# A change to a kernel

A Trainium2 kernel in Tile. Each change is traced through the code before it is run; then its result is given, and at the end why.

## The inputs

From the reference program:

~~~python
D_MODEL = 1024
BATCH = 1
SEQ = 1024
DEPTH = 2
N_MIXERS = 2
RMS_EPS = 1e-6
LN_EPS = 1e-5
GMLP_EXPAND = 2
GMLP_WIDTH = GMLP_EXPAND * D_MODEL
GMLP_CHUNK = 128
GMLP_GROUPS = 8
GMLP_GROUP_WIDTH = GMLP_WIDTH // GMLP_GROUPS
HEAD_DIM = 64
HEADS_PER_GROUP = D_MODEL // HEAD_DIM
DILATED_GROUPS = ((128, 1), (512, 4), (2048, 16))
N_DIL_GROUPS = len(DILATED_GROUPS)
ATTN_WIDTH = HEADS_PER_GROUP * HEAD_DIM
ATTN_BLOCK = 128
ROPE_THETA = 10000.0
N_A_LAYERS = (DEPTH + 1) // 2
N_B_LAYERS = DEPTH // 2
kernel_name = "hybrid_gmlp_dilated_attn_trunk"
_drawn_inputs = setup_inputs
def setup_inputs(seed: int = 0) -> dict:
    key = jax.random.key(seed)
    ks = jax.random.split(key, 12)
    D = D_MODEL
    x = jax.random.normal(ks[0], (BATCH, SEQ, D), jnp.float32)
    norm_pre = 1.0 + 0.05 * jax.random.normal(ks[1], (DEPTH, D), jnp.float32)
    norm_post = 1.0 + 0.05 * jax.random.normal(ks[2], (DEPTH, D), jnp.float32)
    a_w_in = jax.random.normal(ks[3], (N_A_LAYERS, D, 3 * GMLP_WIDTH), jnp.float32) * D ** -0.5
    a_ln_g = 1.0 + 0.05 * jax.random.normal(ks[4], (N_A_LAYERS, GMLP_WIDTH), jnp.float32)
    a_ln_b = 0.02 * jax.random.normal(ks[5], (N_A_LAYERS, GMLP_WIDTH), jnp.float32)
    a_w_s = jax.random.normal(ks[6], (N_A_LAYERS, GMLP_GROUPS, GMLP_CHUNK, GMLP_CHUNK), jnp.float32) * GMLP_CHUNK ** -0.5
    a_b_s = 1.0 + 0.1 * jax.random.normal(ks[7], (N_A_LAYERS, GMLP_GROUPS, GMLP_CHUNK), jnp.float32)
    a_w_out = jax.random.normal(ks[8], (N_A_LAYERS, GMLP_WIDTH, D), jnp.float32) * GMLP_WIDTH ** -0.5
    b_w_in = jax.random.normal(ks[9], (N_B_LAYERS, D, N_DIL_GROUPS * 3 * ATTN_WIDTH + ATTN_WIDTH), jnp.float32) * D ** -0.5
    b_w_out = jax.random.normal(ks[10], (N_B_LAYERS, ATTN_WIDTH, D), jnp.float32) * ATTN_WIDTH ** -0.5
    return {"x": x, "norm_pre": norm_pre, "norm_post": norm_post,
            "a_w_in": a_w_in, "a_ln_g": a_ln_g, "a_ln_b": a_ln_b, "a_w_s": a_w_s,
            "a_b_s": a_b_s, "a_w_out": a_w_out, "b_w_in": b_w_in, "b_w_out": b_w_out}
def setup_inputs(seed=0):
    import zlib
    import numpy as np
    out = dict(_drawn_inputs(seed))
    spreads = {}
    factors = {'a_ln_b': 5.168}
    for name, (base, spread) in spreads.items():
        noise = np.random.default_rng([zlib.crc32(name.encode()), seed]).standard_normal(out[name].shape)
        drawn = base * np.exp(spread * noise) if base else spread * noise
        out[name] = __import__('jax').numpy.asarray(drawn.astype(out[name].dtype))
    for name, factor in factors.items():
        out[name] = (out[name] * factor).astype(out[name].dtype)
    return out
~~~

## The kernel

This version passes the check below.

~~~python
from collections import deque
from contextlib import ExitStack
from itertools import chain
import concourse.bass as bass
import concourse.tile as tile
from concourse import mybir
from concourse._compat import with_exitstack
from concourse.masks import make_identity
F32 = mybir.dt.float32
F32R = mybir.dt.float32r
AF = mybir.ActivationFunctionType
ALU = mybir.AluOpType
P = 128
T = 1024
D = 1024
NT = T // P
NK = D // P
GW = 2048
NG = 8
HD = 64
RATE = 0.125
WAIT = 16
SOON = 300
SLOW = 4
RATE2 = 1.0
RATE3 = 0.16
RMS_EPS = 1e-6
LN_EPS = 1e-5
@with_exitstack
def trunk_kernel(
    ctx: ExitStack,
    tc: tile.TileContext,
    x: bass.AP,
    gpre: bass.AP,
    gpost: bass.AP,
    wv: bass.AP,
    wuz: bass.AP,
    lng: bass.AP,
    lnb: bass.AP,
    wst: bass.AP,
    bsp: bass.AP,
    woa: bass.AP,
    wb: bass.AP,
    wob: bass.AP,
    cosd: bass.AP,
    sind: bass.AP,
    maskd: bass.AP,
    mask2d: bass.AP,
    out: bass.AP,
):
    nc = tc.nc
    const = ctx.enter_context(tc.tile_pool(name="const", bufs=1))
    hpool = ctx.enter_context(tc.tile_pool(name="hpool", bufs=1))
    wp = ctx.enter_context(tc.tile_pool(name="wp", bufs=1))
    dram = ctx.enter_context(tc.tile_pool(name="dram", bufs=1, space=bass.MemoryType.DRAM))
    ps = ctx.enter_context(tc.tile_pool(name="ps", bufs=1, space=bass.MemoryType.PSUM))
    ident = const.tile([P, P], F32, name="ident")
    make_identity(nc, ident)
    nhalf = const.tile([P, 8], F32, name="nhalf")
    nc.vector.memset(nhalf, -0.5)
    x1d = dram.tile([T, D], F32, name="x1d")
    vd = [dram.tile([T, 256], F32, name=f"vd{g}") for g in range(NG)]
    yad = [dram.tile([P, T], F32, name=f"yad{c}") for c in range(16)]
    ybd = [dram.tile([P, T], F32, name=f"ybd{c}") for c in range(6)]
    od = [[[dram.tile([P, T], F32, name=f"od{q}_{pr}_{g}") for g in range(3)] for pr in range(2)] for q in range(4)]
    sd = [[dram.tile([T, 12], F32, name=f"sd{q}_{pr}") for pr in range(2)] for q in range(4)]
    wd = [[dram.tile([3, 2, T], F32, name=f"wd{q}_{pr}") for pr in range(2)] for q in range(4)]
    PSB = {"mm": 3, "s": 2, "t": 2, "o": 1}
    def psum(tag, shape, name):
        return ps.tile(shape, F32, tag=tag, bufs=PSB[tag], name=name)
    def mm3(pso, l_hi, l_lo, r_hi, r_lo, start, stop, chained=False):
        nc.tensor.matmul(out=pso, lhsT=l_hi, rhs=r_hi, start=start, stop=False, skip_group_check=chained)
        nc.tensor.matmul(out=pso, lhsT=l_hi, rhs=r_lo, start=False, stop=False, skip_group_check=chained)
        nc.tensor.matmul(out=pso, lhsT=l_lo, rhs=r_hi, start=False, stop=stop, skip_group_check=chained)
    def add(out, a, b, eng=None):
        (eng or nc.vector).tensor_tensor(out=out, in0=a, in1=b, op=ALU.add)
    def sub(out, a, b, eng=None):
        (eng or nc.vector).tensor_tensor(out=out, in0=a, in1=b, op=ALU.subtract)
    def mul(out, a, b, eng=None):
        (eng or nc.vector).tensor_tensor(out=out, in0=a, in1=b, op=ALU.mult)
    def split(hi, lo, src, lo_eng=None):
        nc.scalar.copy(out=hi, in_=src)
        sub(lo, src, hi.bitcast(F32), lo_eng)
    def rstd_of(pool, sq, name, given=None):
        ms = pool.tile([P, 1], F32, tag="ms", name=f"ms_{name}", bufs=4) if pool else given[:, 0:1]
        add(ms, sq[:, 0:1], sq[:, 1:2])
        nc.vector.tensor_scalar(out=ms, in0=ms, scalar1=1.0 / D, scalar2=RMS_EPS, op0=ALU.mult, op1=ALU.add)
        r = pool.tile([P, 1], F32, tag="rstd", name=f"rstd_{name}", bufs=4) if pool else given[:, 1:2]
        nc.gpsimd.tensor_tensor(out=r, in0=ms, in1=nhalf[:, 0:1], op=ALU.pow)
        return r
    def squares(pool, sq, dh, src, name, junk=None):
        if junk is None:
            junk = pool.tile([P, 512], F32, tag="junk", bufs=1, name=f"jk_{name}_{dh}")
        nc.scalar.activation(out=junk, in_=src, func=AF.Square, accum_out=sq[:, dh:dh + 1])
    def new_ops(name, which=range(1, 8), ops=None):
        his, los = ops or ({}, {})
        for i in which:
            his[i] = hpool.tile([P, 4, 512], F32R, tag=f"ohi{i}", name=f"{name}_hi{i}")
            los[i] = hpool.tile([P, 4, 512], F32R, tag=f"olo{i}", name=f"{name}_lo{i}")
        return his, los
    flip = [0]
    def put_op(ops, i, a, t, name):
        flip[0] ^= 1
        pt = psum("s" if flip[0] else "t", [P, 4, P], f"pt_{name}_{i}")
        for j in range(4):
            nc.tensor.transpose(out=pt[:, j, :], in_=a[:, j * P:(j + 1) * P], identity=ident)
        split(ops[0][i][:, :, t * P:(t + 1) * P], ops[1][i][:, :, t * P:(t + 1) * P], pt)
    def put_top(ops, h0, t, name):
        put_op(ops, 1, h0[:, 0:512], t, name)
        put_op(ops, 2, h0[:, 512:1024], t, name)
    def put_rest(pool, ops, h0, h1, t, name, first):
        a11, a12, a21, a22 = h0[:, 0:512], h0[:, 512:1024], h1[:, 0:512], h1[:, 512:1024]
        s1 = pool.tile([P, 512], F32, tag="sums", bufs=2, name=f"sums_{name}")
        add(s1, a21, a22)
        sub(a21, a11, a21, first)
        sub(a11, s1, a11, nc.gpsimd)
        sub(a12, a12, a11, nc.gpsimd)
        for i, a in ((4, a22), (5, s1), (7, a21), (6, a11), (3, a12)):
            put_op(ops, i, a, t, name)
    HALVES = (slice(0, 512), slice(512, 1024))
    def norm_rows(pool, h, xt, gb, name):
        sq = pool.tile([P, 2], F32, tag="sqn", name=f"sqn_{name}", bufs=4)
        for dh in range(2):
            squares(pool, sq, dh, xt[:, HALVES[dh]], name)
        r = rstd_of(pool, sq, name)
        for hs_ in HALVES:
            nc.vector.scalar_tensor_tensor(out=h[:, hs_], in0=xt[:, hs_], scalar=r, in1=gb[:, hs_], op0=ALU.mult, op1=ALU.mult)
    def wtile(pool, tag, shape, dt, name):
        return pool.tile(shape, dt, tag=tag, bufs=WBUF[id(pool)][tag], name=name)
    WBUF = {id(wp): {"wraw": 5, "wt": 3, "whi": 4, "wlo": 4}}
    class Right:
        def __init__(self, pool, src, shape, name):
            self.pool, self.src, self.shape, self.name = pool, src, shape, name
            self.b, self.raws, self.ops = {}, {}, {}
        def load(self):
            for j in (0, 2, 1, 3):
                self.b[j] = wtile(self.pool, "wraw", self.shape, F32, f"wb{j}_{self.name}")
                nc.sync.dma_start(out=self.b[j], in_=self.src(j))
        def only(self, i):
            j = {1: 0, 2: 2}[i]
            self.raws = {i: wtile(self.pool, "wraw", self.shape, F32, f"we{j}_{self.name}")}
            nc.sync.dma_start(out=self.raws[i], in_=self.src(j))
            self.get(i)
        def sums(self):
            b11, b12, b21, b22 = (self.b[j] for j in range(4))
            t1, t2, t4 = (wtile(self.pool, "wt", self.shape, F32, f"wt{j}_{self.name}") for j in (1, 2, 4))
            sub(t1, b12, b11, nc.gpsimd)
            sub(t2, b22, t1, nc.gpsimd)
            sub(b12, b22, b12, nc.gpsimd)
            sub(t4, b21, t2, nc.gpsimd)
            self.raws = {1: b11, 6: t2, 2: b21, 7: b12, 5: t1, 4: t4, 3: b22}
        def get(self, i):
            hi = wtile(self.pool, "whi", self.shape, F32R, f"whi{i}_{self.name}")
            lo = wtile(self.pool, "wlo", self.shape, F32R, f"wlo{i}_{self.name}")
            split(hi, lo, self.raws[i])
            self.ops[i] = (hi, lo)
    class Chunk:
        def __init__(self, name, tags, new, rights, product, consume, out=lambda th, ct: None, done=None, hooks=None):
            self.name, self.tags, self.new, self.rights = name, tags, new, rights
            self.product, self.consume, self.out, self.done = product, consume, out, done
            self.hooks = hooks or {}
            self.J = range(len(tags) // 3)
            self.loaded, self.ready = False, set()
        def load(self):
            if not self.loaded:
                self.loaded = True
                for w in self.rights:
                    w.load()
                for w in self.rights:
                    w.sums()
        def early(self, i):
            self.ready.add(i)
            for w in self.rights:
                w.only(i)
        def prep(self, i):
            if i not in self.ready:
                self.load()
                self.ready.add(i)
                for w in self.rights:
                    w.get(i)
        def banks(self, n):
            k = len(self.J)
            return [psum(t, [P, 512], f"p{n}{j}_{self.name}") for j, t in enumerate(self.tags[n * k:n * k + k])]
        def news(self, nm):
            return [self.new(f"{nm}_{j}_{self.name}") for j in self.J]
        def each(self, f, *lists):
            for j in self.J:
                f(*(x[j] for x in lists))
        def copied(self, nm, p):
            c = self.news(nm)
            self.each(lambda o, a: nc.scalar.copy(out=o, in_=a), c, p)
            return c
        def run(self, i):
            if i == 1:
                self.pb = self.banks(0)
            elif i == 2:
                self.pa = self.banks(1)
            elif i == 5:
                self.pc = self.banks(2)
            p = self.pa if i == 2 else self.pc if i in (5, 3) else self.pb
            yield from self.product(self, i, p, i in (1, 2, 5))
            if i == 1:
                self.s1 = self.copied("s1", p)
            elif i == 2:
                c = self.out(0, 0) or self.s1
                self.each(add, c, p, self.s1)
                self.consume(0, 0, c)
            elif i == 6:
                self.x1 = self.copied("x1", p)
            elif i == 7:
                x2 = self.copied("x2", p)
                c = self.out(1, 1) or x2
                self.each(add, c, self.pc, x2)
                self.consume(1, 1, c)
            elif i == 4:
                c = self.out(1, 0)
                if c:
                    self.each(lambda o, a: nc.scalar.copy(out=o, in_=a), c, p)
                self.consume(1, 0, c or p)
            elif i == 3:
                c = self.out(0, 1) or self.x1
                self.each(add, c, p, self.x1)
                self.consume(0, 1, c)
                if self.done:
                    self.done()
            if i in self.hooks:
                self.hooks[i]()
    def in_turn(chunks, early=False, banks=5):
        out, n = [], 0
        if early:
            a, b = chunks[:2]
            out = [(a, 1), (a, 2), (b, 1), (b, 2), (a, 6), (a, 5), (a, 7), (b, 6), (a, 4)]
            out += [(a, 3), (b, 5), (b, 7)] if banks == 3 else [(b, 5), (a, 3), (b, 7)]
            n = 2
        for c, last in zip(chunks[n:], [chunks[n - 1] if n else None, *chunks[n:]]):
            if banks == 3:
                out += [(c, 1), (last, 4), (last, 3), (c, 6), (c, 2), (c, 5), (c, 7)]
            else:
                out += [(c, 1), (last, 4), (c, 2), (last, 3), (c, 6), (c, 5), (c, 7)]
        out += [(chunks[-1], 4), (chunks[-1], 3)]
        return [(c, i) for c, i in out if c]
    def pipeline(tasks, ahead, then=()):
        full = [*tasks, *then]
        at = 0
        for n, (c, i) in enumerate(tasks):
            while at < min(len(full), n + ahead + 1):
                full[at][0].prep(full[at][1])
                at += 1
            for d, _ in full[at:at + 2]:
                d.load()
            yield from c.run(i)
    def proj_t(src, ops, new, name, consume, tags=("mm",) * 3, **more):
        w = Right(wp, lambda j: src[:, j], [P, 4, P], name)
        def product(chunk, i, pp, first):
            whi, wlo = w.ops[i]
            for k in range(4):
                mm3(pp[0], whi[:, k, :], wlo[:, k, :], ops[0][i][:, k, :], ops[1][i][:, k, :], first and k == 0, k == 3, True)
                yield
        if "out" in more:
            out = more.pop("out")
            more["out"] = lambda th, ct: [out(th, ct)]
        return Chunk(name, tags, new, [w], product, lambda th, ct, a: consume(th, ct, a[0]), **more)
    def run(gen):
        for _ in gen:
            pass
    actx = ExitStack()
    stp = actx.enter_context(tc.tile_pool(name="stp", bufs=1, reuse_waits="tile"))
    stats = stp.tile([P, NT, NG, 6], F32, name="stats")
    mv = stp.tile([P, NT, 2], F32, name="mv")
    lrs = stp.tile([P, NT], F32, name="lrs")
    lms = stp.tile([P, NT], F32, name="lms")
    aops = new_ops("a", (1, 2))
    with ExitStack() as vctx:
        vp = vctx.enter_context(tc.tile_pool(name="vp", bufs=1, reuse_waits="tile"))
        WBUF[id(vp)] = {"wraw": 4, "wt": 3, "whi": 3, "wlo": 3}
        sp = vctx.enter_context(tc.tile_pool(name="sp", bufs=1, reuse_waits="tile"))
        gb = sp.tile([P, D], F32, name="gb")
        row = {}
        a11 = sp.tile([P, 4, 512], F32, name="a11")
        def stand_in(tag, name):
            return hpool.tile([P, 4, 512], F32, tag=tag, name=name)
        a12, a21, a22 = stand_in("olo3", "a12"), stand_in("olo7", "a21"), stand_in("ohi3", "a22")
        kept = [[a11, a12], [a21, a22]]
        squared = stand_in("ohi6", "squared")
        def newv(n):
            return vp.tile([P, 512], F32, tag="vu", bufs=11, name=f"v_{n}")
        def fast(out, a, b, op):
            nc.vector.scalar_tensor_tensor(out=out, in0=a, scalar=1.0, in1=b, op0=ALU.mult, op1=op)
        def load_row(t):
            row[t] = sp.tile([P, D], F32, tag="row", bufs=4, name=f"row{t}")
            nc.sync.dma_start(out=row[t], in_=x[t * P:(t + 1) * P, :])
        def norm_row(t):
            sq = sp.tile([P, 2], F32, tag="sq", bufs=4, name=f"sqa_{t}")
            junk = squared[:, t % 2 * 2:t % 2 * 2 + 2, :].rearrange("p a b -> p (a b)")
            nc.scalar.activation(out=junk, in_=row[t], func=AF.Square, accum_out=sq[:, 0:1])
            nc.vector.tensor_scalar(out=sq[:, 0:1], in0=sq[:, 0:1], scalar1=1.0 / D, scalar2=RMS_EPS, op0=ALU.mult, op1=ALU.add)
            nc.gpsimd.tensor_tensor(out=sq[:, 1:2], in0=sq[:, 0:1], in1=nhalf[:, 0:1], op=ALU.pow)
            for hs_ in HALVES:
                nc.vector.scalar_tensor_tensor(out=row[t][:, hs_], in0=row[t][:, hs_], scalar=sq[:, 1:2], in1=gb[:, hs_], op0=ALU.mult, op1=ALU.mult)
        def turn_row(t):
            th, ts = t // 4, slice(t % 4 * P, t % 4 * P + P)
            for ch in range(2):
                pt = psum("t", [P, 4, P], f"pta_{t}_{ch}")
                for j in range(4):
                    nc.tensor.transpose(out=pt[:, j, :], in_=row[t][:, (4 * ch + j) * P:(4 * ch + j + 1) * P], identity=ident)
                if th == 0:
                    hi, lo = (aops[n][1 + ch][:, :, ts] for n in range(2))
                    nc.scalar.copy(out=hi, in_=pt)
                    fast(lo, pt, hi.bitcast(F32), ALU.subtract)
                nc.scalar.copy(out=kept[th][ch][:, :, ts], in_=pt)
        def put(i, src, eng=None):
            new_ops("a", (i,), aops)
            for j in range(4):
                hi, lo = aops[0][i][:, j, :], aops[1][i][:, j, :]
                nc.scalar.copy(out=hi, in_=src[:, j, :])
                if eng:
                    sub(lo, src[:, j, :], hi.bitcast(F32), eng)
                else:
                    fast(lo, src[:, j, :], hi.bitcast(F32), ALU.subtract)
        def v_weights(cv):
            return [Right(pool, lambda j, kh=kh: wv[cv, kh, :, j], [P, 2, 256], f"v{cv}{kh}") for kh, pool in enumerate((wp, vp))]
        def v_chunk(cv):
            wk = v_weights(cv)
            def product(chunk, i, pp, first):
                for j in range(2):
                    for jj in range(2):
                        ts = slice((2 * j + jj) * P, (2 * j + jj + 1) * P)
                        for k in range(4):
                            whi, wlo = wk[k // 2].ops[i]
                            mm3(pp[j][:, jj * 256:jj * 256 + 256], aops[0][i][:, k, ts], aops[1][i][:, k, ts], whi[:, k % 2, :], wlo[:, k % 2, :], first and jj == k == 0, k == 3, True)
                return ()
            def consume(th, nh, aps):
                g = 2 * cv + nh
                for j in range(2):
                    o = newv(f"c10_{j}_v{cv}") if (th, nh) == (1, 0) else aps[j]
                    nc.scalar.activation(out=o, in_=aps[j], func=AF.Gelu)
                    for jj in range(2):
                        t = 4 * th + 2 * j + jj
                        nc.vector.bn_stats(out=stats[:, t, g, :], in_=o[:, jj * 256:jj * 256 + 256])
                    r0 = (4 * th + 2 * j) * P
                    nc.sync.dma_start(out=vd[g][r0:r0 + 2 * P, :].rearrange("(b p) c -> p b c", p=P), in_=o.rearrange("p (b c) -> p b c", c=256))
            return Chunk(f"v{cv}", ("mm", "o" if cv % 2 else "mm", "s", "s", *(("s", "s") if cv == 1 else ("t", "t"))), newv, wk, product, consume)
        vs = [v_chunk(cv) for cv in range(4)]
        a, b, c, d = vs
        load_row(0)
        nc.sync.dma_start(out=gb, in_=gpre[0].partition_broadcast(P))
        a.early(1)
        load_row(1)
        load_row(2)
        b.early(1)
        load_row(3)
        for t in range(4):
            norm_row(t)
            turn_row(t)
        a.early(2)
        b.early(2)
        for t in range(4, NT):
            load_row(t)
        run(a.run(1))
        run(b.run(1))
        for t in range(4, NT):
            norm_row(t)
            turn_row(t)
        run(a.run(2))
        run(b.run(2))
        s1, s2, s3 = stand_in("ohi7", "s1"), stand_in("ohi4", "s2"), stand_in("olo4", "s3")
        def each(op, out, l, r):
            for j in range(4):
                fast(out[:, j, :], l[:, j, :], r[:, j, :], op)
        rest = [(a, 5), (a, 6), (a, 7), (b, 5), (b, 6), (a, 4), (a, 3), (b, 7), (c, 1), (b, 4), (b, 3)]
        rest += [(c, i) for i in (2, 6, 5, 7)]
        rest += [(d, 1), (c, 4), (d, 2), (c, 3)] + [(d, i) for i in (6, 5, 7, 4, 3)]
        a.prep(5)
        each(ALU.add, s1, a21, a22)
        put(5, s1)
        a.prep(6)
        each(ALU.subtract, s2, s1, a11)
        put(6, s2)
        each(ALU.subtract, s3, a11, a21)
        a.prep(7)
        put(7, s3)
        run(pipeline(rest[:2], 1, rest[2:]))
        each(ALU.subtract, a11, a12, s2)
        run(pipeline(rest[2:4], 1, rest[4:]))
        put(4, a22, nc.gpsimd)
        put(3, a11)
        run(pipeline(rest[4:], 1))
    for t in range(NT):
        nc.vector.bn_aggr(out=mv[:, t, :], in_=stats[:, t, :, :])
    nc.vector.tensor_scalar(out=lms, in0=mv[:, :, 1], scalar1=LN_EPS, scalar2=None, op0=ALU.add)
    nc.gpsimd.tensor_tensor(out=lrs, in0=lms, in1=nhalf, op=ALU.pow)
    yp = actx.enter_context(tc.tile_pool(name="yp", bufs=1, reuse_waits="tile"))
    with ExitStack() as uctx:
        ap = uctx.enter_context(tc.tile_pool(name="ap", bufs=1, reuse_waits="tile"))
        def newa(n):
            return ap.tile([P, 512], F32, tag="u", bufs=13, name=f"a_{n}")
        AT = ("mm", "t", "mm")
        def uz_chunks(g):
            us, got = {}, {}
            def fetch():
                v = ap.tile([P, NT, 256], F32, tag="v", bufs=2, name=f"v{g}")
                nc.sync.dma_start(out=v, in_=vd[g].rearrange("(b p) c -> p b c", p=P))
                lgb = ap.tile([P, 256], F32, tag="lgb", bufs=2, name=f"lgb{g}")
                lbb = ap.tile([P, 256], F32, tag="lbb", bufs=2, name=f"lbb{g}")
                nc.sync.dma_start(out=lgb, in_=lng[g].partition_broadcast(P))
                nc.sync.dma_start(out=lbb, in_=lnb[g].partition_broadcast(P))
                ws = ap.tile([P, P], F32, tag="ws", bufs=2, name=f"ws{g}")
                nc.sync.dma_start(out=ws, in_=wst[g])
                nc.gpsimd.affine_select(out=ws, in_=ws, pattern=[[1, P]], compare_op=ALU.is_ge, fill=0.0, base=0, channel_multiplier=-1)
                bb = ap.tile([P, P], F32, tag="bb", bufs=2, name=f"bb{g}")
                nc.sync.dma_start(out=bb, in_=bsp[g].partition_broadcast(P))
                got.update(v=v, lgb=lgb, lbb=lbb, ws=ws, bb=bb)
            def normalise():
                v = got["v"]
                for t in range(NT):
                    nc.vector.tensor_scalar(out=v[:, t, :], in0=v[:, t, :], scalar1=mv[:, t, 0:1], scalar2=lrs[:, t:t + 1], op0=ALU.subtract, op1=ALU.mult)
                mul(v, v, got["lgb"].unsqueeze(1).broadcast_to([P, NT, 256]))
                add(v, v, got["lbb"].unsqueeze(1).broadcast_to([P, NT, 256]))
            def u_out(th, ct, c):
                o = newa(f"u10_{g}") if (th, ct) == (1, 0) else c
                nc.scalar.activation(out=o, in_=c, func=AF.Gelu)
                us[th, ct] = o
            def z_out(th, ct, c):
                v, ws, bb = got["v"], got["ws"], got["bb"]
                sz = newa(f"z10_{g}") if (th, ct) == (1, 0) else c
                nc.scalar.activation(out=sz, in_=c, func=AF.Silu)
                psv = psum("s", [P, 4, P], f"psv_{g}_{ct}_{th}")
                for j in range(4):
                    nc.tensor.matmul(out=psv[:, j, :], lhsT=v[:, 4 * th + j, ct * P:ct * P + P], rhs=ws, start=True, stop=True)
                sv = newa(f"sv_{g}_{ct}_{th}")
                add(sv.rearrange("p (n t) -> p n t", t=P), psv, bb.unsqueeze(1).broadcast_to([P, 4, P]))
                mul(sz, sz, us[th, ct], nc.gpsimd)
                mul(sv, sv, sz)
                nc.sync.dma_start(out=yad[2 * g + ct][:, th * 512:th * 512 + 512], in_=sv)
            return [
                proj_t(wuz[2 * g], aops, newa, f"u{g}", u_out, AT, hooks={1: fetch, 6: normalise}),
                proj_t(wuz[2 * g + 1], aops, newa, f"z{g}", z_out, AT),
            ]
        run(pipeline(in_turn([c for g in range(NG) for c in uz_chunks(g)]), 3))
    WK = 9
    bops = new_ops("b")
    with ExitStack() as octx:
        op = octx.enter_context(tc.tile_pool(name="op", bufs=1, reuse_waits="tile"))
        gpb = op.tile([P, D], F32, name="gpb")
        nc.sync.dma_start(out=gpb, in_=gpost[0].partition_broadcast(P))
        g1b = op.tile([P, D], F32, name="g1b")
        nc.sync.dma_start(out=g1b, in_=gpre[1].partition_broadcast(P))
        yts, sq2, hs = {}, {}, {}
        turn = [0]
        def wout_unit(tiles, dh):
            nm = f"{dh}_{tiles[0]}_{len(tiles)}"
            ds_ = slice(dh * 512, dh * 512 + 512)
            h0, h1 = tiles[0] // 4, tiles[-1] // 4 + 1
            nt = len(tiles) // (h1 - h0)
            po = {}
            for t in tiles:
                turn[0] = (turn[0] + 1) % 4
                po[t] = psum("mm" if turn[0] else "o", [P, 512], f"po_{dh}_{t}")
                if t not in yts:
                    yts[t] = op.tile([P, D], F32, tag="wk", bufs=WK, name=f"yt_{t}")
                    sq2[t] = op.tile([P, 2], F32, tag="sq2", bufs=8, name=f"sq2_{t}")
            for c in range(16):
                wr = wtile(wp, "wraw", [P, 512], F32, f"wr_{nm}_{c}")
                nc.sync.dma_start(out=wr, in_=woa[c, dh])
                oh = wtile(wp, "whi", [P, 512], F32R, f"oh_{nm}_{c}")
                ol = wtile(wp, "wlo", [P, 512], F32R, f"ol_{nm}_{c}")
                split(oh, ol, wr)
                yr = yp.tile([P, h1 - h0, nt, P], F32, tag="yr", bufs=4, name=f"yr_{nm}_{c}")
                t0 = tiles[0] % 4 * P
                nc.sync.dma_start(out=yr.rearrange("p h n t -> p h (n t)"), in_=yad[c].rearrange("p (h t) -> p h t", h=2)[:, h0:h1, t0:t0 + nt * P])
                yh = yp.tile([P, len(tiles), P], F32R, tag="yh", bufs=3, name=f"yh_{nm}_{c}")
                yl = yp.tile([P, len(tiles), P], F32R, tag="yl", bufs=3, name=f"yl_{nm}_{c}")
                split(yh, yl, yr.rearrange("p h n t -> p (h n) t"))
                for n, t in enumerate(tiles):
                    mm3(po[t], yh[:, n, :], yl[:, n, :], oh, ol, c == 0, c == 15)
            for t in tiles:
                squares(op, sq2[t], dh, po[t], f"o{t}")
                mul(yts[t][:, ds_], po[t], gpb[:, ds_])
        def post(t):
            r = rstd_of(op, sq2[t], f"pa_{t}")
            xt = op.tile([P, D], F32, tag="wk", bufs=WK, name=f"xr_{t}")
            nc.sync.dma_start(out=xt, in_=x[t * P:(t + 1) * P, :])
            for hs_ in HALVES:
                nc.vector.scalar_tensor_tensor(out=xt[:, hs_], in0=yts[t][:, hs_], scalar=r, in1=xt[:, hs_], op0=ALU.mult, op1=ALU.add)
            nc.sync.dma_start(out=x1d[t * P:(t + 1) * P, :], in_=xt)
            norm_rows(op, yts[t], xt, g1b, f"b{t}")
            hs[t] = yts[t]
            if t < 4:
                put_top(bops, hs[t], t, f"b{t}")
            else:
                put_rest(op, bops, hs[t - 4], hs[t], t - 4, f"b{t - 4}", nc.vector)
        wout_unit((0, 1, 4, 5), 0)
        wout_unit((0, 1, 4, 5), 1)
        for t in (0, 4, 1, 5):
            post(t)
        wout_unit((2, 3, 6, 7), 0)
        wout_unit((2, 3), 1)
        post(2)
        post(3)
        wout_unit((6, 7), 1)
        post(6)
        post(7)
    actx.close()
    bctx = ExitStack()
    bp = bctx.enter_context(tc.tile_pool(name="bp", bufs=1, reuse_waits="tile"))
    def toks(a, g, b0, nb):
        if g == 0:
            return a[:, b0 * P:(b0 + nb) * P]
        if g == 1:
            n = b0 % 2
            return a.rearrange("p (l r) -> p r l", r=4)[:, b0 // 2, n * P:(n + nb) * P]
        return a.rearrange("p (l r) -> p r l", r=8)[:, b0, :]
    RUNS = (1, 4, 8)
    def by_token(a, g):
        return a if g == 0 else a.rearrange("p (l r) -> p r l", r=RUNS[g])
    def by_block(a, g):
        return a if g == 0 else a.rearrange("p (r l) -> p r l", r=RUNS[g])
    def block(a, g, b, prev=0):
        if g == 0:
            return a[:, (b - prev) * P:(b + 1) * P].rearrange("p (n l) -> p n l", l=P)
        if g == 1:
            return a.rearrange("p (n r l) -> p r n l", n=2, r=4)[:, b // 2, b % 2 - prev:b % 2 + 1, :]
        return a.rearrange("p (b n l) -> p b n l", b=8, n=1)[:, b]
    def half_of(a, g, th):
        if g == 2:
            return a.rearrange("p (b n l) -> p n b l", b=8, n=2)[:, th]
        return by_block(a[:, th * 512:th * 512 + 512], g)
    cos_t = bp.tile([P, T], F32, name="cos_t")
    sin_t = bp.tile([P, T], F32, name="sin_t")
    mask = bp.tile([P, 256], F32, name="mask")
    mask2 = bp.tile([P, P], F32, name="mask2")
    nc.sync.dma_start(out=cos_t, in_=cosd)
    nc.sync.dma_start(out=sin_t, in_=sind)
    nc.sync.dma_start(out=mask, in_=maskd)
    nc.sync.dma_start(out=mask2, in_=mask2d)
    def newb(n):
        return bp.tile([P, 512], F32, tag="u", bufs=9, name=f"b_{n}")
    def qk_tile(n):
        return bp.tile([P, T], F32, tag="qk", bufs=5, name=n)
    def v_tile(n):
        return bp.tile([P, D], F32, tag="V", bufs=2, name=n)
    VS, QK, SZ, TURN = {}, {}, {}, {}
    YL = {}
    def v_chunk(q, g):
        vts = {}
        def out(th, ct):
            if ct not in vts:
                vts[ct] = qk_tile(f"vt_{q}_{g}_{ct}")
            return vts[ct][:, th * 512:th * 512 + 512]
        def turned(pr):
            V = v_tile(f"V_{q}_{g}_{pr}").rearrange("p (b h d) -> p b h d", b=8, h=2)
            for b4 in range(2):
                pt = psum("t", [P, 4, P], f"pvt_{q}_{g}_{pr}_{b4}")
                for j in range(4):
                    nc.tensor.transpose(out=pt[:, j, :], in_=toks(vts[pr], g, 4 * b4 + j, 1), identity=ident)
                nc.scalar.copy(out=V[:, 4 * b4:4 * b4 + 4].rearrange("p j h d -> p j (h d)"), in_=pt)
            VS[q, g, pr] = V
            yield
        def done():
            TURN[q, g] = turned(1)
            later(turned(0), 4)
        return proj_t(wb[q * 10 + g * 3], bops, newb, f"bv{q}{g}", lambda th, ct, o: None, out=out, done=done)
    def qk_chunk(q, g, pr):
        nm = f"{q}_{g}_{pr}"
        got = {}
        def qk_out(th, xy, a):
            ts = slice(th * 512, th * 512 + 512)
            c = newb(f"c{xy}{th}_{nm}")
            mul(by_block(c, g), by_token(a, g), by_token(cos_t[:, ts], g))
            s_ = newb(f"s10_{nm}") if (th, xy) == (1, 0) else a
            mul(s_, a, sin_t[:, ts])
            got[th, xy] = (c, s_)
            if (th, 1 - xy) not in got:
                return
            if not QK.get((q, g, pr)):
                QK[q, g, pr] = (qk_tile(f"Q_{nm}"), qk_tile(f"K_{nm}"))
            Qt, Kt = QK[q, g, pr]
            xc, xs = got[th, 0]
            yc, ys = got[th, 1]
            sub(by_block(xc, g), by_block(xc, g), by_token(ys, g))
            add(by_block(yc, g), by_block(yc, g), by_token(xs, g))
            for i, (dst, o) in enumerate(((Qt, 0), (Qt, 64), (Kt, 0), (Kt, 64))):
                nc.sync.dma_start(out=half_of(dst[o:o + 32, :], g, th), in_=by_block(xc[32 * i:32 * i + 32, :], g))
                nc.sync.dma_start(out=half_of(dst[o + 32:o + 64, :], g, th), in_=by_block(yc[32 * i:32 * i + 32, :], g))
        def done():
            later(lambda: attention(q, g, pr), WAIT)
            if (q, g, pr) == (3, 2, 1):
                rate[0] = RATE3
        return proj_t(wb[q * 10 + g * 3 + 1 + pr], bops, newb, f"bqk{nm}", qk_out, done=done)
    def z_chunk(q):
        def z_out(th, ct, c):
            o = newb(f"z10_{q}") if (th, ct) == (1, 0) else c
            nc.scalar.activation(out=o, in_=c, func=AF.Silu)
            if q == 3:
                SZ[q, th, ct] = o
                return
            while (q, ct, th) not in merged:
                step_slow()
            y, kept = newb(f"y_{q}_{ct}_{th}"), ybd[2 * q + ct][:, HALVES[th]]
            nc.sync.dma_start(out=y, in_=kept)
            mul(o, o, y, nc.gpsimd)
            nc.sync.dma_start(out=kept, in_=o)
        return proj_t(wb[q * 10 + 9], bops, newb, f"bz{q}", z_out, hooks={2: lambda: prep(0), 7: lambda: prep(1)} if q == 3 else None)
    merged, through = set(), set()
    slow = deque()
    class Unit:
        def __init__(self, att, u):
            self.q, self.g, self.pr, self.st = att
            self.n = 4 if self.g == 2 else 2
            self.b, self.last = self.n * u, self.n * u + self.n == 8
            self.nm = f"{self.q}_{self.g}_{self.pr}_{u}"
            self.lone = self.g == 2
            if self.lone:
                self.use = [[j] for j in range(4)]
            else:
                self.use = [[2 * j + kk for kk in range(0 if self.prev(self.b + j) else 1, 2)] for j in range(2)]
            self.first = self.use[0][0]
        def prev(self, b):
            return (self.g == 0 and b > 0) or (self.g == 1 and b % 2 == 1)
        def scores(self):
            Qt, Kt = QK[self.q, self.g, self.pr]
            pss = [psum("s", [P, 512], f"s_{self.nm}_{hh}") for hh in range(2)]
            for j, use in enumerate(self.use):
                b, cs = self.b + j, slice(use[0] * P, use[-1] * P + P)
                for hh in range(2):
                    hs_ = slice(64 * hh, 64 * hh + 64)
                    q_ = block(Qt[hs_, :], self.g, b)
                    k_ = block(Kt[hs_, :], self.g, b, len(use) - 1)
                    nc.tensor.matmul(out=pss[hh][:, cs].rearrange("p (n l) -> p n l", l=k_.shape[2]), lhsT=q_, rhs=k_, start=True, stop=True)
            self.S = [bp.tile([P, 512], F32, tag="St", bufs=2, name=f"St_{self.nm}_{hh}") for hh in range(2)]
            with tc.high_priority(SOON):
                for j, use in enumerate(self.use):
                    cs = slice(use[0] * P, use[-1] * P + P)
                    mk = mask2 if self.lone else mask[:, use[0] % 2 * P:256]
                    for hh in range(2):
                        m, z = (self.st[:, self.b + j, hh, i:i + 1] for i in range(2))
                        nc.vector.tensor_tensor_reduce(
                            out=self.S[hh][:, cs], in0=pss[hh][:, cs], in1=mk, scale=-0.125, scalar=3.0e38,
                            op0=ALU.add, op1=ALU.min, accum_out=m)
                        nc.scalar.activation(out=self.S[hh][:, cs], in_=self.S[hh][:, cs], func=AF.Exp, scale=-1.0, bias=m, accum_out=z)
            if self.last:
                self.stats_out()
        def stats_out(self):
            sv, ws, to = self.st.rearrange("p b h s -> p b (h s)"), slice(4 * self.g, 4 * self.g + 4), sd[self.q][self.pr]
            if self.g == 0:
                nc.sync.dma_start(out=to.rearrange("(b i) w -> i b w", i=P)[:, :, ws], in_=sv)
            elif self.g == 1:
                for n in range(2):
                    nc.sync.dma_start(
                        out=to.rearrange("(n i r) w -> n i r w", i=P, r=4)[n, :, :, ws],
                        in_=sv.rearrange("p (r n) w -> n p r w", n=2)[n])
            else:
                nc.sync.dma_start(out=to.rearrange("(i b) w -> i b w", b=8)[:, :, ws], in_=sv)
        def transp(self):
            self.PT = bp.tile([P, 2, 4, P], F32, tag="PT", bufs=2, name=f"PT_{self.nm}")
            pT = [psum("t", [P, 4, P], f"pT_{self.nm}_{hh}") for hh in range(2)]
            for hh in range(2):
                for use in self.use:
                    for k in use:
                        nc.tensor.transpose(out=pT[hh][:, k, :], in_=self.S[hh][:, k * P:k * P + P], identity=ident)
                with tc.high_priority(SOON):
                    nc.scalar.copy(out=self.PT[:, hh, self.first:], in_=pT[hh][:, self.first:])
        def values(self):
            V, w = VS[self.q, self.g, self.pr], self.n * P
            po = psum("o", [P, w], f"po_{self.nm}")
            if self.lone:
                todo = [(self.b + j, j, 1, j * P) for j in range(4)]
            else:
                todo = [(self.b, 1, 2, 0), (self.b + 1, 3, 1, P)]
                if self.first == 0:
                    todo.insert(0, (self.b - 1, 0, 1, 0))
            for n, (kb, k, m, o) in enumerate(todo):
                for hh in range(2):
                    nc.tensor.matmul(
                        out=po[64 * hh:64 * hh + 64, o:o + m * P], lhsT=V[:, kb, hh, :], rhs=self.PT[:, hh, k:k + m, :].rearrange("p k i -> p (k i)"),
                        start=n == 0, stop=n == len(todo) - 1, skip_group_check=True)
            oT = bp.tile([P, 512], F32, tag="oT", bufs=1, name=f"oT_{self.nm}")[:, 0:w]
            with tc.high_priority(SOON):
                nc.scalar.copy(out=oT, in_=po)
            nc.sync.dma_start(out=od[self.q][self.pr][self.g][:, self.b * P:self.b * P + w], in_=oT)
            if self.last:
                through.add((self.q, self.g, self.pr))
            if self.last and self.g == 2 and self.q < 3:
                slow.append(merge(self.q, self.pr))
    def attention(q, g, pr):
        st = bp.tile([P, 8, 2, 2], F32, tag="st", bufs=2, name=f"st_{q}_{g}_{pr}")
        units = [Unit((q, g, pr, st), u) for u in range(2 if g == 2 else 4)]
        return units[:2] + [TURN.pop((q, g))] + units[2:] if pr == 0 else units
    going = [None, None]
    def attend(unit):
        if going[0]:
            going[0].transp()
        if going[1]:
            going[1].values()
        if unit:
            unit.scores()
        going[:] = [unit, going[0]]
    def merge(q, pr, last=False):
        c, nm = 2 * q + pr, f"{q}_{pr}"
        if last:
            os_ = [qk_tile(f"mo_{nm}_{g}") for g in range(3 - pr)] + [v_tile(f"mo_{nm}_2")] * pr
            for g in range(3):
                nc.sync.dma_start(out=os_[g], in_=od[q][pr][g])
            yield
        mg = bp.tile([P, 8, 12], F32, tag="mg", bufs=1, name=f"mg_{nm}")
        nc.sync.dma_start(out=mg, in_=sd[q][pr].rearrange("(b i) w -> i b w", i=P))
        yield
        yield
        mv_ = mg.rearrange("p b (g h s) -> p b g h s", g=3, h=2)
        nmx, sm = mv_[:, :, :, :, 0], mv_[:, :, :, :, 1]
        e = bp.tile([P, 3, 2, 8], F32, tag="e", bufs=1, name=f"e_{nm}")
        eg = [e[:, g].rearrange("p h b -> p b h") for g in range(3)]
        nc.vector.tensor_tensor(out=eg[1], in0=nmx[:, :, 0], in1=nmx[:, :, 1], op=ALU.min)
        nc.vector.tensor_tensor(out=eg[0], in0=eg[1], in1=nmx[:, :, 2], op=ALU.min)
        for g in (2, 1, 0):
            sub(eg[g], eg[0], nmx[:, :, g])
        nc.scalar.activation(out=e, in_=e, func=AF.Exp)
        for g in range(3):
            mul(sm[:, :, g], sm[:, :, g], eg[g])
        total = sm[:, :, 0]
        add(total, total, sm[:, :, 1])
        add(total, total, sm[:, :, 2])
        nc.vector.reciprocal(out=total, in_=total)
        for g in range(3):
            mul(eg[g], eg[g], total)
        yield
        if not last:
            yield
            yield
            yield
        wt_ = psum("t", [P, P], f"wT_{nm}")
        nc.tensor.transpose(out=wt_[0:48, :], in_=e.rearrange("p g h b -> p (g h b)"), identity=ident)
        wT = bp.tile([P, 512], F32, tag="oT", bufs=1, name=f"wTs_{nm}")[0:48, 0:P]
        nc.scalar.copy(out=wT, in_=wt_[0:48, :])
        nc.sync.dma_start(out=wd[q][pr].rearrange("g h (b i) -> (g h b) i", i=P), in_=wT)
        yield
        def load(th, g):
            o = bp.tile([P, 512], F32, tag="mo", bufs=2, name=f"mo_{nm}_{th}_{g}")
            w = bp.tile([P, 512], F32, tag="mw", bufs=2, name=f"mw_{nm}_{th}_{g}")
            src = od[q][pr][g]
            if g == 0:
                nc.sync.dma_start(out=o, in_=src[:, HALVES[th]])
            elif g == 1:
                nc.sync.dma_start(out=o.rearrange("p (r i) -> p r i", r=4), in_=src.rearrange("p (r n i) -> n p r i", r=4, n=2)[th])
            else:
                nc.sync.dma_start(out=o.rearrange("p (b i) -> p b i", b=8), in_=src.rearrange("p (b n i) -> n p b i", b=8, n=2)[th])
            for h in range(2):
                nc.sync.dma_start(out=w[64 * h:64 * h + 64, :], in_=wd[q][pr][g, h, HALVES[th]].partition_broadcast(64))
            return o, w
        def weighted(g, ow):
            o, w = ow
            wv_ = w.rearrange("p (i r) -> p i r", r=RUNS[g])
            mul(wv_, o.rearrange("p (r i) -> p i r", r=RUNS[g]), wv_)
            return w
        if last:
            def whole(tag):
                return bp.tile([P, D], F32, tag=tag, bufs=2, name=f"mw_{tag}_{nm}")
            wide = [whole("V"), None, cos_t] if pr == 0 else [sin_t, whole("PT"), whole("PT")]
            ws_ = [[w[:, hs_] for hs_ in HALVES] if w is not None else
                   [bp.tile([P, 512], F32, tag="mo", bufs=2, name=f"mwh_{nm}_{th}") for th in range(2)] for w in wide]
            def spread(g, h, cols, tile_, hs_):
                nc.sync.dma_start(out=tile_[64 * h:64 * h + 64, cols], in_=wd[q][pr][g, h, hs_].partition_broadcast(64))
            for g in range(3):
                for h in range(2):
                    if (pr, g) == (0, 1):
                        for th in range(2):
                            spread(g, h, slice(0, 512), ws_[g][th], HALVES[th])
                    else:
                        spread(g, h, slice(0, D), wide[g], slice(0, D))
            yield
            for th in range(2):
                ows = []
                for g in range(3):
                    wv_ = ws_[g][th].rearrange("p (i r) -> p i r", r=RUNS[g])
                    ov = os_[g].rearrange("p (r n i) -> p n r i", n=2, r=RUNS[g])[:, th] if g else os_[0][:, HALVES[th]].unsqueeze(1)
                    mul(wv_, ov.rearrange("p r i -> p i r"), wv_)
                    ows.append(ws_[g][th])
                add(ows[0], ows[0], ows[1])
                add(ows[0], ows[0], ows[2])
                sz = SZ[q, th, pr]
                mul(sz, ows[0], sz)
                split(YL[c][:, 0, HALVES[th]], YL[c][:, 1, HALVES[th]], sz)
                yield
            return
        for th in range(2):
            ow0, ow1 = load(th, 0), load(th, 1)
            yield
            acc = ow0[0]
            mul(acc, acc, ow0[1])
            ow2 = load(th, 2)
            add(acc, acc, weighted(1, ow1))
            yield
            add(acc, acc, weighted(2, ow2))
            nc.sync.dma_start(out=ybd[c][:, HALVES[th]], in_=acc)
            merged.add((q, pr, th))
            yield
    side = deque()
    credit, rate = [0.5], [RATE]
    now = [0]
    def later(work, wait=0):
        side.append((now[0] + wait, work))
    def step_side(force=False):
        while side:
            at, work = side[0]
            if at > now[0] and not force:
                return False
            if isinstance(work, Unit):
                side.popleft()
                attend(work)
                return True
            if callable(work):
                side.popleft()
                side.extendleft((at, w) for w in reversed(work()))
                continue
            try:
                next(work)
                return True
            except StopIteration:
                side.popleft()
        if force and any(going):
            attend(None)
            return True
        return False
    def step_slow():
        while slow:
            try:
                next(slow[0])
                return
            except StopIteration:
                slow.popleft()
    def drive(gen):
        for _ in gen:
            now[0] += 1
            if now[0] % SLOW == 0:
                step_slow()
            credit[0] = min(credit[0] + rate[0], 2.0)
            if credit[0] >= 1.0:
                credit[0] -= 1.0
                step_side()
    htags = [f"o{w}{i}" for i in (6, 2, 5, 7, 4, 3) for w in ("hi", "lo")]
    WO = []
    def wo_tile(c, his, los):
        WO.append((his, los))
        for dh in range(2):
            wr = wtile(wp, "wraw", [P, 512], F32, f"bwr_{c}_{dh}")
            nc.sync.dma_start(out=wr, in_=wob[c, dh])
            split(his[dh], los[dh], wr)
    def prep(c):
        YL[c] = hpool.tile([P, 2, T], F32R, tag=htags[2 * c], name=f"yl{c}")
        w = hpool.tile([P, 2, D], F32R, tag=htags[2 * c + 1], name=f"wo{c}")
        wo_tile(c, *([w[:, i, hs_] for hs_ in HALVES] for i in range(2)))
        for th in range(2):
            yr = wtile(wp, "wt", [P, 512], F32, f"byr_{c}_{th}")
            nc.sync.dma_start(out=yr, in_=ybd[c][:, HALVES[th]])
            split(YL[c][:, 0, HALVES[th]], YL[c][:, 1, HALVES[th]], yr, nc.gpsimd)
    chunks = []
    for q in range(4):
        for g in range(3):
            chunks += [v_chunk(q, g), qk_chunk(q, g, 0), qk_chunk(q, g, 1)]
            if 0 < q < 3 and g == 1:
                chunks.append(z_chunk(q - 1))
    chunks += [z_chunk(2), z_chunk(3)]
    tasks = in_turn(chunks, True, 3)
    run(pipeline(tasks[:4], 3, tasks[4:]))
    with tc.manual_schedule(engines={mybir.EngineType.PE}):
        drive(pipeline(tasks[4:], 3))
    for c in (6, 7):
        YL[c] = hpool.tile([P, 2, T], F32R, tag=("ohi1", "olo1")[c - 6], name=f"yl{c}")
    while slow:
        step_slow()
    part = [(t, dh) for t in range(NT) for dh in range(2)]
    PO = {}
    def out_mm(t, dh, cs, tag):
        if (t, dh) not in PO:
            PO[t, dh] = psum(tag, [P, 512], f"bpo_{t}_{dh}")
        tsl = slice(t * P, (t + 1) * P)
        for c in cs:
            mm3(PO[t, dh], YL[c][:, 0, tsl], YL[c][:, 1, tsl], WO[c][0][dh], WO[c][1][dh], c == 0, c == 7)
    def fill():
        for c in range(6):
            if c < 4:
                prep(c + 2)
            for n in range(3):
                out_mm(*part[n], [c], "mm")
                yield
        while step_side(True):
            pass
        for c in (6, 7):
            wo_tile(c, *([wtile(wp, t_, [P, 512], F32R, f"{t_}o{c}{dh}") for dh in range(2)] for t_ in ("whi", "wlo")))
        for n, tag in ((3, "s"), (4, "s"), (5, "o"), (6, "t"), (7, "t")):
            for c in range(6):
                out_mm(*part[n], [c], tag)
                yield
    def ending():
        m = merge(3, 0, True)
        while step_side(True):
            if (3, 2, 0) in through:
                next(m, None)
            yield
        yield from m
        yield from merge(3, 1, True)
    rest = ending()
    for n, _ in enumerate(fill()):
        if (n + 1) * RATE2 // 1 > n * RATE2 // 1:
            next(rest, None)
    run(rest)
    gqb = [bp.tile([P, 2, 256], F32, tag="St", bufs=2, name=f"gqb{dh}").rearrange("p a b -> p (a b)") for dh in range(2)]
    for dh in range(2):
        nc.sync.dma_start(out=gqb[dh], in_=gpost[1, HALVES[dh]].partition_broadcast(P))
    small = bp.tile([P, NT, 4], F32, tag="mg", bufs=1, name="small")
    for t in range(NT):
        tsl = slice(t * P, (t + 1) * P)
        xt = qk_tile(f"bxr_{t}")
        nc.sync.dma_start(out=xt, in_=x1d[tsl, :])
        yt = [newb(f"byt_{t}_{dh}") for dh in range(2)]
        sq = small[:, t, 0:2]
        for dh in range(2):
            out_mm(t, dh, range(6 if (t, dh) in PO else 0, 8), "mm")
            squares(bp, sq, dh, PO[t, dh], f"bo{t}", bp.tile([P, 512], F32, tag="mo", bufs=2, name=f"jk_{t}_{dh}"))
            mul(yt[dh], PO[t, dh], gqb[dh])
        r = rstd_of(None, sq, f"pb_{t}", small[:, t, 2:4])
        for dh, hs_ in enumerate(HALVES):
            nc.vector.scalar_tensor_tensor(out=xt[:, hs_], in0=yt[dh], scalar=r, in1=xt[:, hs_], op0=ALU.mult, op1=ALU.add)
            nc.sync.dma_start(out=out[tsl, hs_], in_=xt[:, hs_])
    bctx.close()
def _consts(np):
    inv = (1.0 / (np.float32(10000.0) ** (np.arange(0, HD, 2, dtype=np.float32) / np.float32(HD)))).astype(np.float32)
    ang = (np.arange(T, dtype=np.float32)[:, None] * inv[None, :]).astype(np.float32)
    cos = np.ascontiguousarray(np.tile(np.cos(ang).astype(np.float32).T, (4, 1)))
    sin = np.ascontiguousarray(np.tile(np.sin(ang).astype(np.float32).T, (4, 1)))
    neg = np.float32(-1.0e30)
    i = np.arange(P)[:, None]
    j = np.arange(2 * P)[None, :]
    rel = P + i - j
    mask = np.where((rel >= 0) & (rel <= P), np.float32(0.0), neg).astype(np.float32)
    j2 = np.arange(P)[None, :]
    mask2 = np.where((i % 2 == j2 % 2) & (j2 <= i), np.float32(0.0), neg).astype(np.float32)
    return cos, sin, mask, mask2
def kernel(x, norm_pre, norm_post, a_w_in, a_ln_g, a_ln_b, a_w_s, a_b_s, a_w_out, b_w_in, b_w_out):
    import numpy as np
    import concourse.bacc as _bacc
    from concourse.bass_utils import run_bass_kernel_spmd as _run
    c = np.ascontiguousarray
    xs = c(np.asarray(x)[0])
    def blocks(w, n):
        return w.reshape(2, 4, P, 2, n).transpose(2, 0, 3, 1, 4).reshape(P, 4, 4, n)
    aw = np.asarray(a_w_in)[0]
    wv = np.stack([blocks(aw[:, GW + 512 * i:GW + 512 * i + 512], 256) for i in range(4)])
    wv = wv.reshape(4, P, 4, 2, 2, 256).transpose(0, 3, 1, 2, 4, 5)
    wuz = np.stack([blocks(aw[:, o + 256 * g:o + 256 * g + 256], P) for g in range(NG) for o in (0, 2 * GW)])
    wst = c(np.asarray(a_w_s)[0].transpose(0, 2, 1))
    woa = np.asarray(a_w_out)[0].reshape(16, P, 2, 512).transpose(0, 2, 1, 3)
    bw = np.asarray(b_w_in)[0]
    cols = []
    for q in range(4):
        for g in range(3):
            b0 = g * 3072
            cols.append(b0 + 2048 + q * 256 + np.arange(256))
            for pr in range(2):
                hA = (4 * q + 2 * pr) * HD
                hB = hA + HD
                r32 = np.arange(32)
                base = [b0 + hA, b0 + hB, b0 + 1024 + hA, b0 + 1024 + hB]
                cols.append(np.concatenate([o + r32 for o in base] + [o + 32 + r32 for o in base]))
        cols.append(9216 + q * 256 + np.arange(256))
    wb = np.stack([blocks(bw[:, cc], P) for cc in cols])
    wob = np.asarray(b_w_out)[0].reshape(8, P, 2, 512).transpose(0, 2, 1, 3)
    cos, sin, mask, mask2 = _consts(np)
    ins = [
        ("x", xs),
        ("gpre", c(np.asarray(norm_pre))),
        ("gpost", c(np.asarray(norm_post))),
        ("wv", c(wv)),
        ("wuz", c(wuz)),
        ("lng", c(np.asarray(a_ln_g)[0].reshape(NG, 256))),
        ("lnb", c(np.asarray(a_ln_b)[0].reshape(NG, 256))),
        ("wst", wst),
        ("bsp", c(np.asarray(a_b_s)[0])),
        ("woa", c(woa)),
        ("wb", c(wb)),
        ("wob", c(wob)),
        ("cosd", cos),
        ("sind", sin),
        ("maskd", mask),
        ("mask2d", mask2),
    ]
    nc = _bacc.Bacc("TRN2", target_bir_lowering=False, num_devices=1, dynamic_dma_scratch_size=1024)
    arrays, args = {}, []
    for name, a in ins:
        arrays[f"in_{name}_dram"] = a
        args.append(nc.dram_tensor(f"in_{name}_dram", a.shape, mybir.dt.from_np(a.dtype), kind="ExternalInput").ap())
    args.append(nc.dram_tensor("out_0_dram", (T, D), F32, kind="ExternalOutput").ap())
    with tile.TileContext(nc) as tc:
        trunk_kernel(tc, *args)
    r = _run(nc, [arrays], core_ids=[0])
    return r.results[0]["out_0_dram"].reshape(1, T, D)
~~~

## The check

Each version is built for the chip and then run in the instruction-level simulator with its race detector on. The run must end, and the outputs must be finite and agree with the reference within bounds. A version can fail by a data race, a semaphore race, a deadlock, NaN or inf, wrong values, a read of memory that it has not written, or a refusal by the build. The simulator fills memory that was never written with NaN and refuses most reads of bytes that still belong to an earlier tile. Tile gives a tile its slot at its first write; tiles of one tag take their slots in the order in which the code first writes them, while other ready work may be reordered; a deadlock over slots is found when the kernel is built.

## Change 1, to the kernel above

~~~diff
--- before.py
+++ after.py
@@ -18,8 +18,8 @@
 GW = 2048
 NG = 8
 HD = 64
-RATE = 0.125
-WAIT = 16
+RATE = 0.13
+WAIT = 14
 SOON = 300
 SLOW = 4
 RATE2 = 1.0
@@ -795,7 +795,7 @@
             merged.add((q, pr, th))
             yield
     side = deque()
-    credit, rate = [0.5], [RATE]
+    credit, rate = [0.75], [RATE]
     now = [0]
     def later(work, wait=0):
         side.append((now[0] + wait, work))
~~~

### Trace

1. Hunks in order.
- `RATE` 0.125 to 0.13: the credit gained per `drive` tick, which sets the pace of `step_side`.
- `WAIT` 16 to 14: the delay before `attention(q, g, pr)` is expanded.
- `credit` starts at 0.75 instead of 0.5.
- No shape, tag or `bufs` changes. What moves is the emission point of users of PSUM "s", "t", "o" and SBUF "qk" (5), "V" (2), "St", "PT", "oT", "st", "mo", "mw", "mg", "e".

2. Ticks. Each task yields four times. `tasks[:4]` runs outside `drive`, then (a,6),(a,5),(a,7),(b,6),(a,4),(a,3),(b,5),(b,7) fill ticks 1 to 32. Chunk k≥2 has (c,1) at base B+1..B+4, B = 32+28(k−2). Chunk k consumes (0,0) at B+20 and (1,1) at B+28, then (1,0) at B+36 and (0,1) with `done` at B+40. Done times are c0 24, c1 44, c2 72, c3 100, c4 128, c5 156.

3. Credit. A step fires when `credit[0] >= 1.0` and is spent even if the queue is idle. Old firings are 4, 12, 20, 28, every 8. New firings are ceil((m−0.75)/0.13): 2, 10, 18, 25, 33, 41, 49, 56, 64, 72, 79, 87, 95, 102, 110, 118, 125, 133, 141, 149, 156, 164, 172, 179, 187. The pattern repeats every 100 ticks.

4. Group (0,0), new schedule.
- `turned(0)` is due at 28 and runs at 33.
- Attention pr0 is due at 44+14 = 58: U0 64, U1 72, TURN 79, U2 87, U3 95.
- Attention pr1 is due at 86: units at 102, 110, 118, 125.
- The next `turned(0)`, due at 104, queues behind and runs at 133.
- The old times were 36; 60, 68, 76, 84, 92; 100, 108, 116, 124; 132. The new schedule here is one to four ticks later.

5. Is a V or QK entry used before it exists? `values` of a unit runs two `attend` calls later. `VS[q,g,0]` is set by `turned(0)`, queued at the v chunk's `done`, ahead of both attentions. `TURN.pop` sits inside the pr0 list, ahead of every pr1 unit. `QK` is complete before `later(lambda: attention(...), WAIT)` is called. The FIFO `side` keeps these orders at any rate.

6. Does "qk" with `bufs=5` deadlock? PE runs under `manual_schedule`, so a PE instruction that needs a new tile cannot come before the last PE reader of the tile it displaces.
- First writes for group (0,0): vt0 (chunk a), vt1 at 24−12, Q0/K0 at 32, Q1/K1 at 60.
- K1 is the sixth tile and needs vt0, freed at 33.
- c3 starts at B = 60. Its vt0' is written at 80 and needs vt1, freed by TURN at 79. Its vt1' is written at 88 and needs Q0, whose last scores run at 95.
- The write at 88 is `add(c, self.pc, x2)` on VectorE, reading an "mm" bank.

7. Does that wait close a cycle? Chunk c3 holds three "mm" banks: pb, pa, pc. The next task (c4,1), ticks 89 to 92, takes a new "mm" bank. pa was freed by its add at 80, so (c4,1) proceeds. (c3,4), ticks 93 to 96, accumulates into pb and needs `x2 = self.copied("x2", p)` on ScalarE, which does not depend on "qk". U3's scores at tick 95 land inside that task, as the old ones landed at 92.

8. The remaining hazards at 88 to 95.
- (c3,3), ticks 97 to 100, accumulates into pc and must wait for the stalled add. The scores at 95 precede it, with one tick of margin.
- U3's `attend` first issues `transp` of U2, whose `S` was produced at 87, and `values` of U1. Its `pss` needs "s" slots released by U2's reduce at 87.
- The weight splits on VectorE issued after 88 feed (c3,4), which was prepped three tasks earlier.
- VectorE is not among the manual engines, so ready work there may be reordered. This group closes.

9. Later groups. A group with g<2 costs 1+5+4 = 10 steps and a group with g=2 costs 6. Each q costs 26 steps over about 240 ticks or more, against about 31 firings or more. The queue drains each cycle, and the higher rate with the shorter wait bounds the lag no worse than before, apart from phase.
- Group (0,1): pr0 is due at 142 and starts at 149, TURN at 164, U3 at 179.
- c6 has B = 144: vt0' at 164, vt1' at 172, (c6,3) from 181.
- U3 at 179 again precedes it. TURN at 164 fires during the fourth yield, before the consume at 164.
- With a new start at most 7 ticks after done+14, and U3 about 31 ticks later, U3 lands by done+52. The limit is 97−44 = done+53, so the bound just holds.

10. Merge and z. `z_out` spins on `while (q, ct, th) not in merged: step_slow()`, which would never end if `merge` were not yet queued. Merge (0,1) is appended at `values` of the last g=2 unit, two attends later, inside group (1,0). The first `z_out` of z_chunk(0) comes after six chunks of q=1. For q=2 the z chunk follows all of q=3. The margin exceeds 80 ticks.

11. Races. All DRAM staging (`x1d`, `vd`, `yad`, `od`, `sd`, `wd`, `ybd`) is in pool tiles, written earlier in program order than read, and `merge` starts only after `self.last`. Arithmetic is unchanged.

12. Weighing. No certain fault appears. The riskiest point is vt1's write into a "qk" slot held by Q until U3's scores. `bufs=5` together with the firing bound of step 9 closes it narrowly. Not every later phase was run by hand, so a slot deadlock at build remains possible. A pass is the forecast.

Verdict before the run: it passes the check (chance of passing: 66 in 100).

### Result

The version passed the check.

## Why change 1 passed

A near version deadlocked:

~~~text
DeadlockException: Deadlock detected!
Tile vt_0_1_1_8093 (needed by I-8094, InstTensorTensor from kernel.py::76) is waiting for a slot of tag 'qk' of pool 'bp' (bufs=5); all of that tag's slots are held by K_0_0_0_7734, K_0_0_1_7925, Q_0_0_0_7733, Q_0_0_1_7924, vt_0_1_0_8043.
Tile wb3_bqk0_1_1_8178 (needed by I-8179, InstDMACopy from kernel.py::138) is waiting for a slot of tag 'wraw' of pool 'wp' (bufs=5); all of that tag's slots are held by wb0_bqk0_1_1_8172, wb1_bqk0_1_0_7944, wb1_bqk0_1_1_8176, wb2_bqk0_1_1_8174, wb3_bqk0_1_0_7946.
[cut]
~~~

From that version to this one:

~~~diff
--- before.py
+++ after.py
@@ -19,6 +19,6 @@
 NG = 8
 HD = 64
-RATE = 0.127
-WAIT = 16
+RATE = 0.13
+WAIT = 14
 SOON = 300
 SLOW = 4
~~~

The weak point is tag "qk" (`bufs=5`). `vt_0_1_1` is first written by `self.each(add, c, self.pc, x2)` after tick 88 and needs the slot of `Q_0_0_0` or `K_0_0_0`, held until the last unit's `scores`. Task (c,3) accumulates into `pc` from tick 97 and waits for that add.

The rule comes from the code, reading `tc.manual_schedule(engines={mybir.EngineType.PE})` as keeping emission order: those scores must be emitted by tick 96, done+52.

By hand (not run): `RATE = 0.13` with credit 0.75 fires at 64, 72, 79, 87, 95. For later groups the start is at most 7 ticks after `WAIT` and four firings span at most 31: 14+7+31 = 52, no margin.

The near version (0.127, due at 60) fires at 65, 73, 81, 89, 97. The scores follow the first (c,3) matmuls, which wait for the add, which waits for the scores. The message fits: `vt_0_1_1_8093`, needed by I-8094 (that add: line 76 of the kernel is the body of `add`), finds "qk" held by both Q/K pairs and `vt_0_1_0_8043`. The "wraw" wait is likely downstream. Either changed line alone clears this group (not run).

The original has the same lines, protected by phase: scores at 92 (limit 96) and 180 (limit 180). That deadlock yields no program; the simulator pass settles nothing about the chip.

The trace in hindsight. The forecast was right. Steps 8 and 9 decided it; the near version's message bears out that cycle. Tick done+53 is the first unsafe one, so the bound has no margin.

False steps:
- Step 4: "old times were 36": `turned(0)` ran at 28, so the shift is one to five ticks.
- Step 6: "Q0/K0 at 32, Q1/K1 at 60": the first pair completes at consume (1,0), ticks 40 and 68.
- Step 7: "as the old ones landed at 92": tick 92 is the last of (c4,1), so the old scores came before (c3,4), not inside it.
- Step 8: splits after 88 "feed (c3,4)": they feed (c4,6) onward.

Steps 6 and 8 rested on unprinted `manual_schedule` behaviour. The pass settles step 12's doubt about later phases: no slot deadlock at build.

To carry over. When pacing constants move where side work is emitted into a manually ordered PE stream, compute the tick of the last PE reader that frees a full tag's slot. Compare it with the first PE instruction that waits for the write awaiting that slot, for the worst phase.
